# A change to a kernel

A Trainium2 kernel in Tile. Each change is traced through the code before it is run; then its result is given, and at the end why.

## The inputs

From the reference program:

~~~python
D_MODEL = 1024
BATCH = 1
SEQ = 256
DEPTH = 1
MOBA_HEADS = 8
MOBA_HEAD_DIM = 64
MOBA_BLOCK = 256
MOBA_TOPK = 3
MOBA_Q_CHUNK = 16
MOBA_WIDTH = MOBA_HEADS * MOBA_HEAD_DIM
DIFF_HEADS = 4
DIFF_HEAD_DIM = 64
DIFF_Q_BLOCK = 128
DIFF_WIDTH = DIFF_HEADS * 2 * DIFF_HEAD_DIM
N_BRANCHES = 2
IN_COLS = 3 * MOBA_WIDTH + 3 * DIFF_WIDTH + N_BRANCHES * D_MODEL
D_FF = -(-8 * D_MODEL // (3 * 256)) * 256
NORM_EPS = 1e-6
SUBLN_EPS = 1e-5
ALIBI_MAX_BIAS = 8.0
NEG = -1e30
kernel_name = 'hybrid_moba_diffattn_gated_sandwich_block'
_drawn_inputs = setup_inputs
def setup_inputs(seed: int = 0) -> dict:
    key = jax.random.key(seed)
    ks = jax.random.split(key, 17)
    L, D = DEPTH, D_MODEL
    def normal(k, shape, scale):
        return jax.random.normal(k, shape, dtype=jnp.float32) * scale
    def gain(k, n):
        return 1.0 + normal(k, (L, n), 0.05)
    return {
        'x': normal(ks[0], (BATCH, SEQ, D), 1.0),
        'norm_mix_pre_g': gain(ks[1], D),
        'w_in': normal(ks[2], (L, D, IN_COLS), D ** -0.5),
        'w_branch_a': normal(ks[3], (L, MOBA_WIDTH, D), MOBA_WIDTH ** -0.5),
        'w_branch_b': normal(ks[4], (L, DIFF_WIDTH, D), DIFF_WIDTH ** -0.5),
        'lam_q1': normal(ks[5], (L, DIFF_HEAD_DIM), 0.1),
        'lam_k1': normal(ks[6], (L, DIFF_HEAD_DIM), 0.1),
        'lam_q2': normal(ks[7], (L, DIFF_HEAD_DIM), 0.1),
        'lam_k2': normal(ks[8], (L, DIFF_HEAD_DIM), 0.1),
        'diff_subln_g': gain(ks[9], 2 * DIFF_HEAD_DIM),
        'w_out': normal(ks[10], (L, D, D), D ** -0.5),
        'norm_mix_post_g': gain(ks[11], D),
        'norm_ffn_pre_g': gain(ks[12], D),
        'w_gate': normal(ks[13], (L, D, D_FF), D ** -0.5),
        'w_up': normal(ks[14], (L, D, D_FF), D ** -0.5),
        'w_down': normal(ks[15], (L, D_FF, D), D_FF ** -0.5),
        'norm_ffn_post_g': gain(ks[16], D),
    }
def setup_inputs(seed=0):
    import zlib
    import numpy as np
    out = dict(_drawn_inputs(seed))
    spreads = {}
    factors = {}
    for name, (base, spread) in spreads.items():
        noise = np.random.default_rng([zlib.crc32(name.encode()), seed]).standard_normal(out[name].shape)
        drawn = base * np.exp(spread * noise) if base else spread * noise
        out[name] = __import__('jax').numpy.asarray(drawn.astype(out[name].dtype))
    for name, factor in factors.items():
        out[name] = (out[name] * factor).astype(out[name].dtype)
    return out
~~~

## The kernel

This version passes the check below. Parts that the changes do not touch are left out, as marked.

~~~python
import math
from contextlib import ExitStack
import numpy as np
import concourse.bass as bass
import concourse.tile as tile
from concourse import mybir
from concourse.masks import make_identity
from concourse._compat import with_exitstack
import concourse._compat as _compat
def _quiet(msg, *args, **kwargs):
    pass
_compat.warn_once_per_call_stack = _quiet
# ... lines 13 to 17 left out
OP = mybir.AluOpType
AX = mybir.AxisListType
P = 128
D = 1024
S = 256
NT = S // P
KT = D // P
HD = 64
NPAIR = 8
DFF = 2816
NFF = DFF // P
NORM_EPS = 1e-6
SUBLN_EPS = 1e-5
LAM_INIT = 0.8 - 0.6 * math.exp(-0.3 * 0)
MASK = -1e30
AHEAD = 4
WB = 5
RB = 7
NWARM = 8
def _slopes():
    n = 12
    sl = [float(np.float32(2.0 ** (-8.0 * i / n))) for i in range(1, n + 1)]
    diff = [2, 5, 8, 11]
    moba = [i for i in range(n) if i not in diff]
    return [sl[i] for i in moba] + [sl[i] for i in diff]
@with_exitstack
def tile_hybrid_block(
    ctx: ExitStack,
    tc: tile.TileContext,
    x: bass.AP,
    norm_mix_pre_g: bass.AP,
    w_in: bass.AP,
    w_branch_a: bass.AP,
    w_branch_b: bass.AP,
    lam_q1: bass.AP,
    lam_k1: bass.AP,
    lam_q2: bass.AP,
    lam_k2: bass.AP,
    diff_subln_g: bass.AP,
    w_out: bass.AP,
    norm_mix_post_g: bass.AP,
    norm_ffn_pre_g: bass.AP,
    w_gate: bass.AP,
    w_up: bass.AP,
    w_down: bass.AP,
    norm_ffn_post_g: bass.AP,
    out: bass.AP,
):
    nc = tc.nc
    PSUM = bass.MemoryType.PSUM
    ctx.enter_context(tc.manual_schedule())
    const = ctx.enter_context(tc.tile_pool(name="const", bufs=1))
    wpool = ctx.enter_context(tc.tile_pool(name="wpool", bufs=WB))
    work = ctx.enter_context(tc.tile_pool(name="work", bufs=2))
# ... lines 72 to 84 stand in the diff
        return lambda t: t[:, j, :]
    def wide_half(j):
        return lambda t: t[:, 0, j * 512:(j + 1) * 512]
    def col_half(j):
        return lambda t: t[:, :, j * P:(j + 1) * P]
    for g in range(10):
        for kc in range(4):
            r = raw_of(w_in, kc * 2 * P, 2, g * 512, 512)
            granule(("p", g, kc), (r, row_half(0)), (r, row_half(1)), 2)
            halves += [(("p", g, kc), 0), (("p", g, kc), 1)]
    for cc in range(4):
        ra = raw_of(w_branch_a, 0, 4, cc * 256, 256)
        rb = raw_of(w_branch_b, 0, 4, cc * 256, 256)
        for j in range(2):
            granule(("ab", 2 * cc + j), (ra, col_half(j)), (rb, col_half(j)), 8)
    for k in range(KT):
        r = raw_of(w_out, k * P, 1, 0, 1024)
        granule(("z", k), (r, wide_half(0)), (r, wide_half(1)), 2)
    for f2 in range(NFF // 2):
        for nm, w in (("g", w_gate), ("u", w_up)):
            r0 = raw_of(w, 0, 4, f2 * 256, 256)
            r1 = raw_of(w, 4 * P, 4, f2 * 256, 256)
            for j in range(2):
                granule((nm, 2 * f2 + j), (r0, col_half(j)), (r1, col_half(j)), 8)
        for j in range(2):
            r = raw_of(w_down, (2 * f2 + j) * P, 1, 0, 1024)
            granule(("d", 2 * f2 + j), (r, wide_half(0)), (r, wide_half(1)), 2)
    mix_order = [("ab", 0), ("ab", 1), ("ab", 2), ("z", 0), ("ab", 3), ("z", 1), ("ab", 4), ("z", 2), ("ab", 5),
                 ("z", 3), ("ab", 6), ("ab", 7)]
    for n in mix_order:
        halves += [(n, 0), (n, 1)]
    for h in range(2):
        halves += [(("z", k), h) for k in range(4, KT)]
    extra += [(("g", 0), 0), (("g", 0), 1), (("u", 0), 0), (("u", 0), 1)]
    NTAIL = 4
    for f in range(1, NFF):
        halves += [(("g", f), 0), (("g", f), 1), (("u", f), 0), (("u", f), 1)]
        if f <= NFF - NTAIL:
            halves += [(("d", f - 1), 0), (("d", f - 1), 1)]
    for h in range(2):
        halves += [(("d", f), h) for f in range(NFF - NTAIL, NFF)]
    seq = list(halves)
    at = seq.index((("g", 1), 0))
    seq[at:at] = extra
    raw_order = []
    for n, h in seq:
        r = gran[n]["src"][h][0]
        if r not in raw_order:
            raw_order.append(r)
    cur = dict(raw=0, half=0, extra=0)
    def load_raws():
        while cur["raw"] < len(raw_order):
            i = cur["raw"]
            if i >= RB and raw_order[i - RB]["uses"] > 0:
                break
            r = raw_order[i]
            t = wpool.tile([P, 1024], F32, tag="raw", name="wraw", bufs=RB)
# ... lines 142 to 175 stand in the diff
        nc.tensor.matmul(dst, lh, rl, start=False, stop=False)
        nc.tensor.matmul(dst, ll, rh, start=False, stop=stop)
    def split(src, hi, lo, scale=None):
        if scale is None:
            nc.scalar.activation(hi, src, AF.Copy)
            nc.vector.tensor_tensor(lo, src, hi.bitcast(F32), op=OP.subtract)
        else:
            nc.scalar.activation(hi, src, AF.Copy, scale=scale)
            nc.vector.scalar_tensor_tensor(lo, src, scale, hi.bitcast(F32), op0=OP.mult, op1=OP.subtract)
    half_at = {h: i for i, h in enumerate(halves)}
    active = []
    def run(slots, ahead, starts={}):
        need = [max([half_at[h] + 1 for h in s["need"] if h in half_at], default=0) for s in slots]
        for i, s in enumerate(slots):
            split_to(max(need[:i + 1 + ahead(i)], default=0))
            for th in starts.get(i, []):
                active.append(th)
            s["pe"]()
            for f in s.get("post", []):
                f()
            for th in list(active):
                try:
                    next(th)
                except StopIteration:
                    active.remove(th)
    warm = work.tile([P, D], BF16, tag="scr", name="warm", bufs=1)
    nc.vector.memset(warm, 0.0)
    xt = const.tile([P, NT, D], F32, tag="xt", name="xt")
    def load_x(k0, n):
        cs = slice(k0 * P, (k0 + n) * P)
        nc.sync.dma_start(xt[:, :, cs], x[0, :, cs].rearrange("(t p) c -> p t c", p=P))
    def load_raw_parts(i):
        r = raw_order[i]
        t = wpool.tile([P, 1024], F32, tag="raw", name="wraw", bufs=RB)
        r["tile"] = t.rearrange("p (a c) -> p a c", a=r["a"])
        cur["raw"] += 1
        return [lambda a=a: nc.sync.dma_start(r["tile"][:, a, :], r["view"][:, a, :]) for a in range(r["a"])]
    grow = const.tile([17, P], F32, tag="grow", name="grow")
    load_x(0, 1)
    parts = load_raw_parts(0)
# ... lines 216 to 226 left out
    load_raws()
    ident = const.tile([P, P], F32, tag="ident", name="ident")
    make_identity(nc, ident)
    mhalf = const.tile([P, 1], F32, tag="mhalf", name="mhalf")
    nc.gpsimd.memset(mhalf, -0.5)
    ones = const.tile([P, P], F32, tag="ones", name="ones")
    nc.gpsimd.memset(ones, 1.0)
    wb = ps("t")
    for _ in range(NWARM):
        nc.tensor.matmul(wb, warm[:, 0:P], warm[:, 0:512], start=True, stop=True)
    gT = const.tile([P, 17], F32, tag="gT", name="gT")
    def gains(a, b):
        pg = ps("t")
        nc.tensor.transpose(pg[:, 0:b - a], grow[a:b, :], ident[a:b, a:b])
        nc.vector.tensor_copy(gT[:, a:b], pg[:, 0:b - a])
    def rstd(ms, n, eps, pool_tag, second=None):
        e = work.tile([P, 2], F32, tag="rs_e", name="rs_e", bufs=4)
        r = const.tile([P, 2], F32, tag=pool_tag, name=pool_tag) if pool_tag else \
            work.tile([P, 2], F32, tag="rs_r", name="rs_r", bufs=4)
        if second is None:
            nc.vector.tensor_scalar(e[:, 0:n], ms, eps, None, op0=OP.add)
        else:
            nc.vector.scalar_tensor_tensor(e[:, 0:n], ms, eps, second, op0=OP.add, op1=OP.add)
        nc.gpsimd.tensor_tensor(r[:, 0:n], e[:, 0:n], mhalf.to_broadcast([P, n]) if n > 1 else mhalf, op=OP.pow)
        return r
    def mean_sq(src, dst):
        scr = work.tile([P, D], BF16, tag="scr", name="scr", bufs=1)
        nc.scalar.activation(scr, src, AF.Square, scale=1.0 / math.sqrt(D), accum_out=dst)
    def row_bcast(r, dst):
        b = ps("t")
        for t in range(NT):
            dg = work.tile([P, P], F32, tag="dg", name="dg")
            nc.vector.tensor_scalar(dg, ident, r[:, t:t + 1], None, op0=OP.mult)
            nc.tensor.matmul(b[:, t * P:(t + 1) * P], ones, dg, start=True, stop=True)
        nc.vector.tensor_copy(dst, b[:, 0:S])
    hTh = const.tile([P, KT, S], F32R, tag="hTh", name="hTh")
    hTl = const.tile([P, KT, S], F32R, tag="hTl", name="hTl")
    def x_T(k):
        b = ps("s")
        for t in range(NT):
            nc.tensor.transpose(b[:, t * P:(t + 1) * P], xt[:, t, k * P:(k + 1) * P], ident)
        return b
    def x_split(k, b):
        split(b[:, 0:S], hTh[:, k, :], hTl[:, k, :], scale=gT[:, k:k + 1])
    gains(0, 8)
    b0 = x_T(0)
    x_split(0, b0)
    split_to(1)
    b1 = x_T(1)
    x_split(1, b1)
    split_to(2)
    def x_thread():
        for k in range(2, KT):
# ... lines 280 to 285 stand in the diff
    def norm_thread():
        for t in range(NT):
            mean_sq(xt[:, t, :], ms1[:, t:t + 1])
            yield
        rs1.append(rstd(ms1, 2, NORM_EPS, "rs1"))
        yield
        row_bcast(rs1[0], R1)
    slopes = _slopes()
    nd = work.tile([P, S], F32, tag="fv", name="nd")
    nc.gpsimd.iota(nd, pattern=[[1, S]], base=-P, channel_multiplier=-1, allow_small_or_imprecise_dtypes=True)
    bias = const.tile([P, 12, S], F32, tag="bias", name="bias")
    kbd = []
    for p in range(4):
        kbd.append(const.tile([P, 2, S], F32, tag=f"kbd{p}", name=f"kbd{p}"))
        nc.gpsimd.memset(kbd[p], 0.0)
    for h in range(12):
        nc.gpsimd.tensor_scalar(bias[:, h, :], nd, 8.0 * slopes[h], None, op0=OP.mult)
        nc.gpsimd.affine_select(bias[:, h, :], bias[:, h, :], pattern=[[-1, S]], base=P, channel_multiplier=1,
                                compare_op=OP.is_ge, fill=8.0 * MASK)
    lam = const.tile([P, 1], F32, tag="lam", name="lam")
    def small_thread():
        lv = work.tile([P, 4, HD], F32, tag="fv", name="lv")
        for i, v in enumerate((lam_q1, lam_q2, lam_k1, lam_k2)):
            nc.gpsimd.dma_start(lv[:, i, :], bass.AP(tensor=v.tensor, offset=v.offset, ap=[[0, P], [1, HD]]))
        nc.gpsimd.dma_start(grow[8:16, :], norm_ffn_pre_g.rearrange("o (k p) -> (o k) p", p=P))
        nc.gpsimd.dma_start(grow[16:17, :], diff_subln_g)
        for _ in range(4):
            yield
        lp = work.tile([P, 2, HD], F32, tag="lp", name="lp", bufs=1)
        nc.vector.tensor_tensor(lp, lv[:, 0:2, :], lv[:, 2:4, :], op=OP.mult)
        lsum = work.tile([P, 2], F32, tag="rs_e", name="lsum", bufs=4)
        nc.vector.tensor_reduce(lsum, lp, axis=AX.X, op=OP.add)
        lexp = work.tile([P, 2], F32, tag="rs_r", name="lexp", bufs=4)
        nc.scalar.activation(lexp, lsum, AF.Exp)
        yield
        nc.vector.tensor_tensor(lam, lexp[:, 0:1], lexp[:, 1:2], op=OP.subtract)
        nc.vector.tensor_scalar(lam, lam, LAM_INIT, None, op0=OP.add)
        gains(0, 17)
        nc.vector.tensor_scalar(gT[:, 16:17], gT[:, 16:17], 1.0 - LAM_INIT, None, op0=OP.mult)
    qT = {}
    vhl = const.tile([P, 2, NT, 512], F32R, tag="vhl", name="vhl")
    vh, vl = vhl[:, 0, :, :], vhl[:, 1, :, :]
    dv = const.tile([P, NT, 512], F32, tag="dv", name="dv")
    gate = const.tile([P, KT, 2, S], F32, tag="gate", name="gate")
# ... lines 330 to 360 stand in the diff
                n = ("p", g, kc)
                need = [(n, i)] if first and kc < 3 else [(n, 0), (n, 1)]
                post = [lambda c=c: evac(c, acc[c][:, 0:S]) for c in (2 * i, 2 * i + 1)] if kc == 3 else []
                out_.append(dict(pe=lambda kc=kc, i=i: pe(kc, i), need=need, post=post))
        return out_
    def group_N(g, evac):
        acc, out_ = [], []
# ... lines 368 to 378 stand in the diff
                n = ("p", g, kc)
                post = [lambda t=t: evac(t, acc[t])] if kc == 3 else []
                out_.append(dict(pe=lambda kc=kc, t=t: pe(kc, t), need=[(n, 0), (n, 1)], post=post))
        return out_
    yh, yl = {}, {}
    for nm in "ab":
        yh[nm] = const.tile([P, 4, S], F32R, tag=f"yh{nm}", name=f"yh{nm}")
        yl[nm] = const.tile([P, 4, S], F32R, tag=f"yl{nm}", name=f"yl{nm}")
    def maps(p):
        sb, es, rcs = {}, {}, {}
        for t in (1, 0):
            n = P * (t + 1)
            sb[t] = ps("s")
            nc.tensor.matmul(sb[t][:, 0:2 * n], qT[p][:, t * P:(t + 1) * P], kbd[p % 4][:, :, 0:n],
                             start=True, stop=True)
        yield
        for t in (1, 0):
            yield
            n = P * (t + 1)
            e = work.tile([P, 2, S], F32, tag="e", name="e", bufs=4)
            nmx = work.tile([P, 2], F32, tag="nmx", name="nmx", bufs=4)
            sm = work.tile([P, 2], F32, tag="sm", name="sm", bufs=4)
            rc = work.tile([P, 2], F32, tag="rc", name="rc", bufs=4)
            for m in range(2):
                h = 2 * p + m if p < 4 else 8 + p - 4
                nc.vector.tensor_tensor_reduce(e[:, m, 0:n], sb[t][:, m * n:(m + 1) * n], bias[:, h, S - n:S],
                                               op0=OP.add, op1=OP.min, scale=-0.125, scalar=3e38,
                                               accum_out=nmx[:, m:m + 1])
                nc.scalar.activation(e[:, m, 0:n], e[:, m, 0:n], AF.Exp, bias=nmx[:, m:m + 1], scale=-1.0,
                                     accum_out=sm[:, m:m + 1])
            es[t], rcs[t] = e, (rc, sm)
        yield
        return es, rcs
    def moba(p):
        es, rcs = yield from maps(p)
        for t in (1, 0):
            n = P * (t + 1)
            rc, sm = rcs[t]
            nc.vector.reciprocal(rc, sm)
            for m in range(2):
                nc.vector.tensor_scalar(es[t][:, m, 0:n], es[t][:, m, 0:n], rc[:, m:m + 1], None, op0=OP.mult)
            yield
        yield
        pt = []
        for kt in range(NT):
            nq = NT - kt
            b = ps("t" if kt == 0 else "pv")[:, 0:2 * nq * P].rearrange("p (m q) -> p m q", m=2)
            for m in range(2):
                for t in range(kt, NT):
                    nc.tensor.transpose(b[:, m, (t - kt) * P:(t - kt + 1) * P], es[t][:, m, kt * P:(kt + 1) * P],
                                        ident)
            pt.append(b)
        pp = []
        for kt in range(NT):
            yield
            nq = NT - kt
            h = work.tile([P, 2, nq * P], F32R, tag=f"ph{kt}", name="ph", bufs=1)
            l = work.tile([P, 2, nq * P], F32R, tag=f"pl{kt}", name="pl", bufs=1)
            split(pt[kt], h, l)
            pp.append((h, l))
        yield
        yield
        y = ps("pv").rearrange("p (m q) -> p m q", m=2)
        for kt in range(NT):
            mm3(y[:, :, kt * P:S], (vh[:, kt, p * P:(p + 1) * P], vl[:, kt, p * P:(p + 1) * P]), pp[kt],
                start=kt == 0, stop=kt == NT - 1)
        yield
        for m in range(2):
            r = slice(m * HD, (m + 1) * HD)
            split(y[r, m, :], yh["a"][r, p, :], yl["a"][r, p, :])
    def diff(p):
        hd = p - 4
        vs = slice(hd * P, (hd + 1) * P)
        es, rcs = yield from maps(p)
        for t in (1, 0):
            n = P * (t + 1)
# ... lines 455 to 462 stand in the diff
        yield
        b = ps("t")
        nc.tensor.transpose(b[:, 0:P], es[0][:, 0, 0:P], ident)
        nc.tensor.transpose(b[:, P:2 * P], es[1][:, 0, 0:P], ident)
        nc.tensor.transpose(b[:, 2 * P:3 * P], es[1][:, 0, P:S], ident)
        yield
        aT = work.tile([P, 3 * P], F32, tag="ph0", name="aT", bufs=1)
        nc.scalar.activation(aT, b[:, 0:3 * P], AF.Copy)
        yield
        y = ps("pv")
        nc.tensor.matmul(y[:, 0:P], aT[:, 0:P], dv[:, 0, vs], start=True, stop=True)
        nc.tensor.matmul(y[:, P:S], aT[:, P:2 * P], dv[:, 0, vs], start=True, stop=False)
        nc.tensor.matmul(y[:, P:S], aT[:, 2 * P:3 * P], dv[:, 1, vs], start=False, stop=True)
        yield
        ms = work.tile([P, 2], F32, tag="dms", name="dms", bufs=2)
        scr = work.tile([P, P], BF16, tag="scr", name="dscr", bufs=1)
        for t in range(NT):
            nc.scalar.activation(scr, y[:, t * P:(t + 1) * P], AF.Square, scale=1.0 / math.sqrt(2 * HD),
                                 accum_out=ms[:, t:t + 1])
        yield
        r = rstd(ms, 2, SUBLN_EPS, None)
        yield
        yn = work.tile([P, S], F32, tag="pl0", name="yn", bufs=1)
        for t in range(NT):
            nc.vector.tensor_scalar(yn[:, t * P:(t + 1) * P], y[:, t * P:(t + 1) * P], r[:, t:t + 1], None,
                                    op0=OP.mult)
        yield
        yield
        b = ps("t")
        for t in range(NT):
# ... lines 493 to 507 stand in the diff
            try:
                next(th)
            except StopIteration:
                active.remove(th)
    def post_gain(v):
        g = const.tile([P, D], F32, tag="gp", name="gp")
        nc.sync.dma_start(g, bass.AP(tensor=v.tensor, offset=v.offset, ap=[[0, P], [1, D]]))
        return g
    gp1 = post_gain(norm_mix_post_g)
    mTh = const.tile([P, KT, S], F32R, tag="bias", name="mTh")
    mTl = const.tile([P, KT, S], F32R, tag="vhl", name="mTl")
    side = ["s", "s", "t", "pv"]
    def sig(c):
        nc.scalar.activation(gate[:, c, :, :], gate[:, c, :, :], AF.Sigmoid)
    def ab_slots(c):
        bank = []
# ... lines 524 to 548 stand in the diff
        def pe(hf):
            if not zb:
                zb.extend([[ps("acc") for _ in range(2)] for _ in range(NT)])
            for t in range(NT):
                out_part(zb, name, lhs, [k], t, hf, last)
        return [dict(pe=lambda h=h: pe(h), need=[((name, k), h)]) for h in range(2)]
    def z_tail(name, ks, lhs, t, last):
        return [dict(pe=lambda h=h, i=i: out_part(zb, name, lhs, ks[2 * i:2 * i + 2], t, h, last),
# ... lines 557 to 562 stand in the diff
        slots += ab_slots(i) if n == "ab" else z_slots("z", i, m_of, KT - 1)
    def post_norm(zt, gp, zscale=None):
        ms = work.tile([P, 2], F32, tag="pms", name="pms", bufs=2)
        zg = work.tile([P, D], F32, tag="h", name="zg")
        sc = 1.0 / math.sqrt(D)
        if zscale is not None:
            zs = work.tile([P, 1], F32, tag="zs", name="zs")
# ... lines 570 to 585 stand in the diff
    def add_x(xout, zg, r, xin, c0, c1):
        nc.vector.scalar_tensor_tensor(xout[:, c0:c1], zg[:, c0:c1], r[:, 0:1], xin[:, c0:c1], op0=OP.mult, op1=OP.add)
    def x2_T(t, k0, n):
# ... lines 589 to 632 stand in the diff
        mean_sq(xt[:, t, :], ms2[:, t:t + 1])
    rs2 = rstd(ms2, 2, NORM_EPS, "rs1")
    R2 = const.tile([P, S], F32, tag="R1", name="R2")
    gp2 = post_gain(norm_ffn_post_g)
    fT = {}
    def f_of(f):
        return fT[f]
    def ff_act(f, gp_, up_):
        gs = work.tile([P, S], F32, tag="mg", name="gs")
        nc.vector.tensor_tensor(gs, gp_, R2, op=OP.mult)
        nc.scalar.activation(gs, gs, AF.Silu)
        fv = work.tile([P, S], F32, tag="fv", name="fv")
        nc.vector.tensor_tensor(fv, up_, gs, op=OP.mult)
        h = work.tile([P, S], F32R, tag="q", name="fth", bufs=10)
        l = work.tile([P, S], F32R, tag="q", name="ftl", bufs=10)
        split(fv, h, l)
        fT[f] = (h, l)
    def gu_slots(f):
        bank = []
# ... lines 652 to 660 stand in the diff
        return sl
    def r2():
        b = ps("t")
        for t in range(NT):
            nc.tensor.matmul(b[:, t * P:(t + 1) * P], ones, dgs[t], start=True, stop=True)
        nc.vector.tensor_copy(R2, b[:, 0:S])
        ff_act(0, fgs, fu[:, 0:S])
    zb.clear()
    dgs = []
    for t in range(NT):
        dg = work.tile([P, P], F32, tag="dg", name="dg")
        nc.vector.tensor_scalar(dg, ident, rs2[:, t:t + 1], None, op0=OP.mult)
        dgs.append(dg)
    fgs = work.tile([P, S], F32, tag="lp", name="fgs", bufs=1)
    nc.scalar.activation(fgs, fg[:, 0:S], AF.Copy)
    slots = []
    for f in range(1, NFF):
        slots += gu_slots(f)
        if f == 1:
            slots[1]["post"] = [r2]
        if f <= NFF - NTAIL:
            slots += z_slots("d", f - 1, f_of, NFF - 1)
    tail = list(range(NFF - NTAIL, NFF))
    t0 = z_tail("d", tail, f_of, 0, NFF - 1)
    t1 = z_tail("d", tail, f_of, 1, NFF - 1)
    pn = []
# ... lines 687 to 702 stand in the diff
        'diff_subln_g', 'w_out', 'norm_mix_post_g', 'norm_ffn_pre_g', 'w_gate', 'w_up', 'w_down',
        'norm_ffn_post_g']
def kernel(**inputs):
    import concourse.bacc as _bacc
    from concourse.bass_utils import run_bass_kernel_spmd as _run
    nc = _bacc.Bacc("TRN2", target_bir_lowering=False, num_devices=1)
    arrays, args = {}, []
    for name in _INS:
        a = np.ascontiguousarray(inputs[name])
        arrays[f"in_{name}_dram"] = a
        args.append(nc.dram_tensor(f"in_{name}_dram", a.shape, mybir.dt.from_np(a.dtype), kind="ExternalInput").ap())
    args.append(nc.dram_tensor("out_0_dram", (1, S, D), F32, kind="ExternalOutput").ap())
    with tile.TileContext(nc) as tc:
        tile_hybrid_block(tc, *args)
    r = _run(nc, [arrays], core_ids=[0])
    return r.results[0]["out_0_dram"]
~~~

## The check

Each version is built for the chip and then run in the instruction-level simulator with its race detector on. The run must end, and the outputs must be finite and agree with the reference within bounds. A version can fail by a data race, a semaphore race, a deadlock, NaN or inf, wrong values, a read of memory that it has not written, or a refusal by the build. The simulator fills memory that was never written with NaN and refuses most reads of bytes that still belong to an earlier tile. Tile gives a tile its slot at its first write; tiles of one tag take their slots in the order in which the code first writes them, while other ready work may be reordered; a deadlock over slots is found when the kernel is built. The race detector takes semaphore waits and drains, with what follows from them, as order. Queue order serves between TensorE's matmuls and transposes, except in the row-tile case below; on another engine it does not order a compute instruction's write after an earlier compute instruction's read, whatever the distance. It also counts as data races, when nothing orders them, two engines on one PSUM bank and 32-partition quadrant, reads included; two matmuls from different row tiles of one tiling mode into one bank and quadrant; and two Pool instructions in which different Q7 cores both read or both write the same 16 partitions, the cores being counted from each operand's start partition. A wait on an engine's compute instruction covers its earlier compute instructions. Most reads of SBUF or PSUM bytes last written under another tensor's name are refused, padding included.

## Change 1, to the kernel above

~~~diff
--- before.py
+++ after.py
@@ -72,13 +72,13 @@
     psum = ctx.enter_context(tc.tile_pool(name="psum", bufs=1, space=PSUM))
     def ps(tag):
         return psum.tile([P, 512], F32, tag=tag, bufs={"acc": 4, "s": 2}.get(tag, 1), name=tag)
-    raws, gran, halves, extra = [], {}, [], []
+    raws, gran, halves, extra, place = [], {}, [], [], {}
     def raw_of(w, r0, nr, c0, ncol):
         raws.append(dict(view=w[0, r0:r0 + nr * P, c0:c0 + ncol].rearrange("(a p) c -> p a c", p=P),
                          a=nr, c=ncol, uses=0, tile=None))
         return raws[-1]
     def granule(name, h0, h1, a):
-        gran[name] = dict(src=(h0, h1), a=a, done=[False, False], hi=None, lo=None)
+        gran[name] = dict(src=(h0, h1), a=a // 2, hi=None, lo=None)
         for r, _ in (h0, h1):
             r["uses"] += 1
     def row_half(j):
@@ -142,34 +142,31 @@
             r["tile"] = t.rearrange("p (a c) -> p a c", a=r["a"])
             nc.sync.dma_start(r["tile"], r["view"])
             cur["raw"] += 1
-    def split_half(n, h, special=None):
+    def split_half(n, h):
         g = gran[n]
         if g["hi"] is None:
-            if special is None:
+            if n in place:
+                g["hi"], g["lo"] = place[n]()
+            else:
                 hi = wpool.tile([P, 1024], F32R, tag="hi", name="whi")
                 lo = wpool.tile([P, 1024], F32R, tag="lo", name="wlo")
-            else:
-                hi, lo = special
-            g["hi"], g["lo"] = hi, lo
+                g["hi"], g["lo"] = [[t[:, 0:512], t[:, 512:1024]] for t in (hi, lo)]
         r, view = g["src"][h]
         src = view(r["tile"])
-        hs = slice(h * 512, (h + 1) * 512)
-        hi, lo = g["hi"][:, hs], g["lo"][:, hs]
-        if len(src.shape) == 3:
-            hi = hi.rearrange("p (a c) -> p a c", a=src.shape[1])
-            lo = lo.rearrange("p (a c) -> p a c", a=src.shape[1])
+        hi, lo = [t[h].rearrange("p (a c) -> p a c", a=g["a"]) for t in (g["hi"], g["lo"])]
+        if len(src.shape) == 2:
+            hi, lo = hi[:, 0, :], lo[:, 0, :]
         nc.scalar.activation(hi, src, AF.Copy)
         nc.vector.tensor_tensor(lo, src, hi.bitcast(F32), op=OP.subtract)
-        g["done"][h] = True
         r["uses"] -= 1
         load_raws()
     def split_to(n):
         while cur["half"] < min(n, len(halves)):
             split_half(*halves[cur["half"]])
             cur["half"] += 1
-    def W(n):
+    def W(n, h):
         g = gran[n]
-        return (g["hi"].rearrange("p (a c) -> p a c", a=g["a"]), g["lo"].rearrange("p (a c) -> p a c", a=g["a"]))
+        return [t[h].rearrange("p (a c) -> p a c", a=g["a"]) for t in (g["hi"], g["lo"])]
     def mm3(dst, l, r, start, stop):
         (lh, ll), (rh, rl) = l, r
         nc.tensor.matmul(dst, lh, rh, start=start, stop=False)
@@ -280,6 +277,23 @@
             b = x_T(k)
             x_split(k, b)
             yield
+    xg = [work.tile([P, 4, S], F32, tag="h", name="xg") for _ in range(2)]
+    def recon_thread():
+        for k in range(KT):
+            nc.gpsimd.tensor_tensor(xg[k // 4][:, k % 4, :], hTh[:, k, :].bitcast(F32), hTl[:, k, :].bitcast(F32),
+                                    op=OP.add)
+            yield
+    def rescale_thread():
+        for k in range(KT):
+            v = xg[k // 4][:, k % 4, :]
+            nc.vector.tensor_tensor(v, v, R1, op=OP.mult)
+            if k % 2 == 1:
+                continue
+        for k in range(KT):
+            split(xg[k // 4][:, k % 4, :], hTh[:, k, :], hTl[:, k, :])
+            if k % 2 == 1:
+                yield
+                yield
     ms1 = const.tile([P, 2], F32, tag="ms1", name="ms1")
     R1 = const.tile([P, S], F32, tag="R1", name="R1")
     rs1 = []
@@ -330,31 +344,40 @@
     def ev_q(base):
         def f(c, a):
             q = work.tile([P, S], F32, tag="q", name="q", bufs=10)
-            nc.vector.tensor_tensor(q, a, R1, op=OP.mult)
+            if base == 0:
+                nc.vector.tensor_tensor(q, a, R1, op=OP.mult)
+            else:
+                nc.scalar.activation(q, a, AF.Copy)
             qT[base + c] = q
         return f
-    def ev_k(c, a):
-        nc.vector.tensor_tensor(kbd[c][0:HD, 0, :], a[0:HD, :], R1[0:HD, :], op=OP.mult)
-        nc.vector.tensor_tensor(kbd[c][HD:P, 1, :], a[HD:P, :], R1[HD:P, :], op=OP.mult)
+    def ev_k(base):
+        def f(c, a):
+            for m in range(2):
+                r = slice(m * HD, (m + 1) * HD)
+                if base == 0:
+                    nc.vector.tensor_tensor(kbd[c][r, m, :], a[r, :], R1[r, :], op=OP.mult)
+                else:
+                    nc.scalar.activation(kbd[c][r, m, :], a[r, :], AF.Copy)
+        return f
     def ev_mv(t, a):
-        split(a, vh[:, t, :], vl[:, t, :], scale=rs1[0][:, t:t + 1])
+        split(a, vh[:, t, :], vl[:, t, :])
     def ev_dv(t, a):
-        nc.scalar.activation(dv[:, t, :], a, AF.Copy, scale=rs1[0][:, t:t + 1])
+        nc.scalar.activation(dv[:, t, :], a, AF.Copy)
     def ev_gate(base, s):
         def f(c, a):
-            nc.vector.tensor_tensor(gate[:, base + c, s, :], a, R1, op=OP.mult)
+            nc.scalar.activation(gate[:, base + c, s, :], a, AF.Copy)
         return f
     def group_T(g, evac, first=False):
         acc, out_ = [], []
         def pe(kc, i):
             if not acc:
                 acc.extend(ps("acc") for _ in range(4))
-            hi, lo = W(("p", g, kc))
+            w = [W(("p", g, kc), j) if (not first or kc == 3 or j == i) else None for j in range(2)]
             by_k = first and kc < 3
             for c, j in ([(c, i) for c in range(4)] if by_k else
                          [(c, j) for c in (2 * i, 2 * i + 1) for j in range(2)]):
                 k = kc * 2 + j
-                mm3(acc[c][:, 0:S], (hi[:, j, c * P:(c + 1) * P], lo[:, j, c * P:(c + 1) * P]),
+                mm3(acc[c][:, 0:S], [t[:, 0, c * P:(c + 1) * P] for t in w[j]],
                     (hTh[:, k, :], hTl[:, k, :]), start=k == 0, stop=k == KT - 1)
         for kc in range(4):
             for i in range(2):
@@ -368,11 +391,10 @@
         def pe(kc, t):
             if not acc:
                 acc.extend(ps("acc") for _ in range(NT))
-            hi, lo = W(("p", g, kc))
             for j in range(2):
                 k = kc * 2 + j
                 ts_ = slice(t * P, (t + 1) * P)
-                mm3(acc[t], (hTh[:, k, ts_], hTl[:, k, ts_]), (hi[:, j, :], lo[:, j, :]),
+                mm3(acc[t], (hTh[:, k, ts_], hTl[:, k, ts_]), [v[:, 0, :] for v in W(("p", g, kc), j)],
                     start=k == 0, stop=k == KT - 1)
         for kc in range(4):
             for t in range(NT):
@@ -455,8 +477,7 @@
             e = es[t]
             rc, sm = rcs[t]
             nc.vector.reciprocal(rc, sm)
-            nc.vector.tensor_tensor(rc[:, 1:2], rc[:, 1:2], lam, op=OP.mult)
-            nc.vector.tensor_scalar(e[:, 1, 0:n], e[:, 1, 0:n], rc[:, 1:2], None, op0=OP.mult)
+            nc.vector.tensor_scalar(e[:, 1, 0:n], e[:, 1, 0:n], rc[:, 1:2], lam, op0=OP.mult, op1=OP.mult)
             nc.vector.scalar_tensor_tensor(e[:, 0, 0:n], e[:, 0, 0:n], rc[:, 0:1], e[:, 1, 0:n],
                                            op0=OP.mult, op1=OP.subtract)
             yield
@@ -493,15 +514,15 @@
             nc.tensor.transpose(b[:, t * P:(t + 1) * P], yn[:, t * P:(t + 1) * P], ident)
         yield
         split(b[:, 0:S], yh["b"][:, hd, :], yl["b"][:, hd, :], scale=gT[:, 16:17])
-    slots = group_T(0, ev_q(0), first=True) + group_T(1, ev_k) + group_N(2, ev_mv)
-    slots += group_T(3, ev_q(4)) + group_T(4, ev_k) + group_N(5, ev_dv)
+    slots = group_T(0, ev_q(0), first=True) + group_T(1, ev_k(0)) + group_N(2, ev_mv)
+    slots += group_T(3, ev_q(4)) + group_T(4, ev_k(4)) + group_N(5, ev_dv)
     for s in range(2):
         for g in range(2):
             slots += group_T(6 + 2 * s + g, ev_gate(4 * g, s))
-    starts = {0: [x_thread()], 2: [norm_thread()], 8: [small_thread()]}
+    starts = {0: [x_thread()], 2: [norm_thread()], 6: [recon_thread()], 7: [small_thread()], 9: [rescale_thread()]}
     for p in range(4):
-        starts[17 + 7 * p] = [moba(p)]
-        starts[42 + 8 * p] = [diff(4 + p)]
+        starts[17 + 6 * p] = [moba(p)]
+        starts[41 + 7 * p] = [diff(4 + p)]
     run(slots, lambda i: AHEAD if i >= 6 else 1 if i < 3 else 2, starts)
     while active:
         for th in list(active):
@@ -524,25 +545,24 @@
         def pe(s):
             if s == 0:
                 bank.append(ps(side[c % 4]))
-            wh, wl = W(("ab", c))
+            wh, wl = W(("ab", c), s)
             nm = "ab"[s]
             for k in range(4):
-                mm3(bank[0][:, s * S:(s + 1) * S], (wh[:, 4 * s + k, :], wl[:, 4 * s + k, :]),
+                mm3(bank[0][:, s * S:(s + 1) * S], (wh[:, k, :], wl[:, k, :]),
                     (yh[nm][:, k, :], yl[nm][:, k, :]), start=k == 0, stop=k == 3)
         def post():
             pr = work.tile([P, 2, S], F32, tag="e", name="pr", bufs=4)
             nc.vector.tensor_tensor(pr.rearrange("p a q -> p (a q)"), bank[0],
                                     gate[:, c, :, :].rearrange("p a q -> p (a q)"), op=OP.mult)
             mg = work.tile([P, S], F32, tag="mg", name="mg")
-            nc.vector.tensor_tensor(mg, pr[:, 0, :], pr[:, 1, :], op=OP.add)
+            nc.gpsimd.tensor_tensor(mg, pr[:, 0, :], pr[:, 1, :], op=OP.add)
             split(mg, mTh[:, c, :], mTl[:, c, :])
         return [dict(pe=lambda: pe(0), need=[(("ab", c), 0)], post=[lambda: sig(c + 1)] if c + 1 < KT else []),
                 dict(pe=lambda: pe(1), need=[(("ab", c), 1)], post=[post])]
     def out_part(z, name, lhs, ks, t, hf, last):
         ts_ = slice(t * P, (t + 1) * P)
         for k in ks:
-            wh, wl = W((name, k))
-            mm3(z[t][hf], (lhs(k)[0][:, ts_], lhs(k)[1][:, ts_]), (wh[:, hf, :], wl[:, hf, :]),
+            mm3(z[t][hf], (lhs(k)[0][:, ts_], lhs(k)[1][:, ts_]), [v[:, 0, :] for v in W((name, k), hf)],
                 start=k == 0, stop=k == last)
     zb = []
     def z_slots(name, k, lhs, last):
@@ -557,6 +577,18 @@
                      need=[((name, k), h) for k in ks[2 * i:2 * i + 2]]) for h in range(2) for i in range(2)]
     def m_of(k):
         return mTh[:, k, :], mTl[:, k, :]
+    def in_gate(i):
+        def f():
+            t = const.tile([P, 4, 1024], F32R, tag="gate", name="wextra") if i == 0 else in_gate.tile
+            in_gate.tile = t
+            return [[[t[:, 2 * i + v, h * 512:(h + 1) * 512] for h in range(2)] for v in range(2)]][0]
+        return f
+    def in_kbd():
+        t = [const.tile([P, 512], F32R, tag=f"kbd{i}", name="wextra") for i in range(4)]
+        return t[0:2], t[2:4]
+    place[("z", 7)] = in_kbd
+    place[("g", 0)], place[("u", 0)] = in_gate(0), in_gate(1)
+    place[("d", NFF - 2)], place[("d", NFF - 1)] = in_gate(0), in_gate(1)
     sig(0)
     slots = []
     for n, i in mix_order:
@@ -570,16 +602,23 @@
             nc.vector.tensor_scalar(zs, zscale, sc, None, op0=OP.mult)
             sc = zs
         def stat(hf):
-            hs = slice(hf * 512, (hf + 1) * 512)
             scr = work.tile([P, 512], BF16, tag="scr", name="scr", bufs=1)
             nc.scalar.activation(scr, zt[hf], AF.Square, scale=sc, accum_out=ms[:, hf:hf + 1])
+        def gain(hf):
+            hs = slice(hf * 512, (hf + 1) * 512)
             if zscale is None:
                 nc.vector.tensor_tensor(zg[:, hs], zt[hf], gp[:, hs], op=OP.mult)
             else:
                 nc.vector.scalar_tensor_tensor(zg[:, hs], zt[hf], zscale, gp[:, hs], op0=OP.mult, op1=OP.mult)
-        def fin():
-            return rstd(ms[:, 0:1], 1, NORM_EPS, None, second=ms[:, 1:2])
-        return stat, fin, zg
+        def first():
+            stat(0)
+            gain(0)
+        def last():
+            stat(1)
+            r = rstd(ms[:, 0:1], 1, NORM_EPS, None, second=ms[:, 1:2])
+            gain(1)
+            return r
+        return first, last, zg
     h2h = const.tile([P, KT, S], F32R, tag="hTh", name="h2h")
     h2l = const.tile([P, KT, S], F32R, tag="hTl", name="h2l")
     ms2 = const.tile([P, 2], F32, tag="ms1", name="ms2")
@@ -589,44 +628,41 @@
         b = ps("s")
         for k in range(k0, k0 + n):
             nc.tensor.transpose(b[:, (k - k0) * P:(k - k0 + 1) * P], xt[:, t, k * P:(k + 1) * P], ident)
+        ts_ = slice(t * P, (t + 1) * P)
         for k in range(k0, k0 + n):
-            split(b[:, (k - k0) * P:(k - k0 + 1) * P], h2h[:, k, t * P:(t + 1) * P], h2l[:, k, t * P:(t + 1) * P],
-                  scale=gT[:, 8 + k:9 + k])
-    special = const.tile([P, 4, 1024], F32R, tag="gate", name="wfirst")
+            nc.scalar.activation(h2h[:, k, ts_], b[:, (k - k0) * P:(k - k0 + 1) * P], AF.Copy, scale=gT[:, 8 + k:9 + k])
+        for k in range(k0, k0 + n):
+            nc.vector.scalar_tensor_tensor(h2l[:, k, ts_], b[:, (k - k0) * P:(k - k0 + 1) * P], gT[:, 8 + k:9 + k],
+                                           h2h[:, k, ts_].bitcast(F32), op0=OP.mult, op1=OP.subtract)
     def split_extra():
-        n, h = extra[cur["extra"]]
-        i = 0 if n[0] == "g" else 2
-        split_half(n, h, (special[:, i, :], special[:, i + 1, :]))
+        split_half(*extra[cur["extra"]])
         cur["extra"] += 1
     t0 = z_tail("z", [4, 5, 6, 7], m_of, 0, KT - 1)
     t1 = z_tail("z", [4, 5, 6, 7], m_of, 1, KT - 1)
     pn = []
     def norm2(t):
         pn.append(post_norm(zb[t], gp1))
-    t0[0]["post"] = [split_extra]
-    t0[1]["post"] = [split_extra, lambda: norm2(0), lambda: pn[0][0](0)]
-    t0[2]["post"] = [split_extra]
-    t0[3]["post"] = [lambda: pn[0][0](1)]
     def c0():
         r = pn[0][1]()
         for c in range(0, D, 256):
             add_x(xt[:, 0, :], pn[0][2], r, xt[:, 0, :], c, c + 256)
-    t1[0]["post"] = [c0, split_extra]
-    t1[1]["post"] = [lambda: norm2(1), lambda: pn[1][0](0)]
-    t1[2]["post"] = [lambda: x2_T(0, 0, 4)]
-    t1[3]["post"] = [lambda: x2_T(0, 4, 4), lambda: pn[1][0](1)]
+    t0[0]["post"] = [split_extra, split_extra]
+    t0[1]["post"] = [lambda: norm2(0), lambda: pn[0][0](), split_extra]
+    t0[2]["post"] = [split_extra]
+    t0[3]["post"] = [c0]
+    t1[1]["post"] = [lambda: x2_T(0, 0, 2), lambda: x2_T(0, 2, 2), lambda: norm2(1), lambda: pn[1][0]()]
+    t1[2]["post"] = [lambda: x2_T(0, 4, 2), lambda: x2_T(0, 6, 2)]
     slots += t0 + t1
     nmix = len(slots)
     run(slots, lambda i: AHEAD if i < nmix - 8 else 0)
     r = pn[1][1]()
     fg, fu = ps("t"), ps("pv")
-    wg, wu = W(("g", 0)), W(("u", 0))
     for c in range(4):
         add_x(xt[:, 1, :], pn[1][2], r, xt[:, 1, :], c * 256, (c + 1) * 256)
         x2_T(1, 2 * c, 2)
         for k in (2 * c, 2 * c + 1):
-            for b, w in ((fg, wg), (fu, wu)):
-                mm3(b[:, 0:S], (w[0][:, k, :], w[1][:, k, :]), (h2h[:, k, :], h2l[:, k, :]),
+            for b, nm in ((fg, "g"), (fu, "u")):
+                mm3(b[:, 0:S], [v[:, k % 4, :] for v in W((nm, 0), k // 4)], (h2h[:, k, :], h2l[:, k, :]),
                     start=k == 0, stop=k == KT - 1)
         split_to(half_at[(("g", 1), 0)] + c + 1)
     for t in range(NT):
@@ -652,9 +688,9 @@
         def pe(s, h):
             if not bank:
                 bank.append(ps("s"))
-            w = W(("gu"[s], f))
+            w = W(("gu"[s], f), h)
             for k in range(4 * h, 4 * h + 4):
-                mm3(bank[0][:, s * S:(s + 1) * S], (w[0][:, k, :], w[1][:, k, :]), (h2h[:, k, :], h2l[:, k, :]),
+                mm3(bank[0][:, s * S:(s + 1) * S], [v[:, k % 4, :] for v in w], (h2h[:, k, :], h2l[:, k, :]),
                     start=k == 0, stop=k == KT - 1)
         sl = [dict(pe=lambda s=s, h=h: pe(s, h), need=[(("gu"[s], f), h)]) for s in range(2) for h in range(2)]
         sl[3]["post"] = [lambda: ff_act(f, bank[0][:, 0:S], bank[0][:, S:2 * S])]
@@ -687,16 +723,17 @@
     def norm3(t):
         pn.append(post_norm(zb[t], gp2, zscale=rs2[:, t:t + 1]))
     def finish(t):
-        stat, fin, zg = pn[t]
-        r = fin()
-        for c in range(2):
-            for q in range(2):
-                add_x(zg, zg, r, xt[:, t, :], c * 512 + q * 256, c * 512 + q * 256 + 256)
-            nc.sync.dma_start(out[0, t * P:(t + 1) * P, c * 512:(c + 1) * 512], zg[:, c * 512:(c + 1) * 512])
-    t0[1]["post"] = [lambda: norm3(0), lambda: norm3(1), lambda: pn[0][0](0)]
-    t0[3]["post"] = [lambda: pn[0][0](1), lambda: finish(0)]
-    t1[1]["post"] = [lambda: pn[1][0](0)]
-    t1[3]["post"] = [lambda: pn[1][0](1), lambda: finish(1)]
+        first, last, zg = pn[t]
+        r = last()
+        for c in range(4):
+            add_x(zg, zg, r, xt[:, t, :], c * 256, (c + 1) * 256)
+            if c % 2 == 1:
+                hs = slice((c - 1) * 256, (c + 1) * 256)
+                nc.sync.dma_start(out[0, t * P:(t + 1) * P, hs], zg[:, hs])
+    t0[1]["post"] = [lambda: norm3(0), lambda: norm3(1), lambda: pn[0][0]()]
+    t0[3]["post"] = [lambda: finish(0)]
+    t1[1]["post"] = [lambda: pn[1][0]()]
+    t1[3]["post"] = [lambda: finish(1)]
     slots += t0 + t1
     run(slots, lambda i: AHEAD)
 _INS = ['x', 'norm_mix_pre_g', 'w_in', 'w_branch_a', 'w_branch_b', 'lam_q1', 'lam_k1', 'lam_q2', 'lam_k2',
~~~

### Trace

1. Hunks in order.
 - `ps`/`granule`: adds `place`, halves `a`, drops `done`.
 - `split_half`/`W`: `hi`/`lo` become lists of two 512-column halves (tags "hi", "lo", or a placed tile).
 - New `xg` (work, tag "h", two tiles [P,4,S]), `recon_thread` on Pool, `rescale_thread` on Vector and Scalar; both touch `hTh`/`hTl`.
 - Evacuations `ev_q` and `ev_k` lose R1 outside base 0, `ev_gate` loses R1, and `ev_mv` and `ev_dv` lose the `rs1` scale.
 - `group_T`/`group_N` take weights per half.
 - `diff`: `lam` becomes a second pointer scalar.
 - `starts`: 6 for recon, 7 for small, 9 for rescale, 17+6p and 41+7p.
 - `ab_slots`: merge add goes to Pool. `out_part`: per-half weights.
 - `in_gate`, `in_kbd`: weights in tags "gate" and "kbd0..3".
 - `post_norm`, `x2_T`, tail posts, `finish`: reordered.

2. Granule shapes. ("p",g,kc) has a=2, now 1: a half is [P,512] viewed as [P,1,512]; `row_half` gives a 2-D source, so `hi[:, 0, :]` matches. ("ab",c) has 8, now 4: a half is [P,4,128], and `col_half` gives [P,4,128]. ("g",f) is alike, indexed `v[:, k % 4, :]` with half `k // 4`; k=7 gives half 1, row 3. ("z",k) is [P,1,512]. All agree with the operands of `mm3`.

3. `group_T` weights: for first and kc<3, slot i=0 fetches only half 0, and `by_k` uses only j=i. At kc=3 both halves are fetched, with `need=[(n, 0), (n, 1)]`. `w[j]` is never None where used.

4. The running of threads. Per slot, `run` appends the starts, calls `pe` and `post`, then does one `next(th)` for every active thread. `x_thread` starts at slot 0 and handles k=2 at slot 0 through k=7 at slot 5. `norm_thread` starts at slot 2: sums at 2 and 3, `rstd` at 4, `row_bcast(rs1[0], R1)` at 5. So all of `hTh`/`hTl` and R1 have been written before slot 6. A suspicion that recon reads unwritten `hTh` is closed by these counts.

5. Is unscaled h still needed when rescale overwrites it? Group 1 covers slots 8 to 15; slot 9 is kc=1's predecessor, kc=0, i=1, the last use of k=0,1. Rescale splits k=0,1 after slot 9's `pe`. Two yields follow, so k=2,3 are split after slot 11, k=4,5 after 13, k=6,7 after 15. Group 1 therefore multiplies unscaled h throughout, and `ev_k(0)` applies R1. Group 2 begins at 16 with rewritten h, and `ev_mv` applies no scale. The placement of the second loop is consistent.

6. Does rescale's first loop find its inputs? `recon_thread` ends each trip with `yield`, so it does one k per slot: k=0 at slot 6, k=1 at 7, k=2 at 8, k=3 at 9, k=4 at 10, k=7 at 13. The first loop of rescale is
 `nc.vector.tensor_tensor(v, v, R1, op=OP.mult)` followed by `if k % 2 == 1: continue`.
 That `continue` is at the end of the body and yields nothing. Hence the first `next` at slot 9 runs all eight multiplies, then splits k=0 and k=1. Recon stands before rescale in `active` (appended at 6 against 9), so k=3 has been written when the multiplies are issued, but k=4, 5, 6 and 7 have not.

7. Who else writes `xg[1]` before slot 9? `xg[k // 4]` is `xg[1]` only for k≥4. Its first recon write is at slot 10. Before that the only instructions naming it are the multiplies themselves, at k=4 to 7, the first of which reads `xg[1][:, 0, :]` and writes the same bytes. The tile's slot is taken at that write, so the operand read covers bytes nobody has written under this name. The tag "h" otherwise appears as `zg` in `post_norm`, later in the code. The printed lines show no memset. Could the scheduler move recon's k=4 write ahead of the multiply? The multiply precedes it in traced order on the same bytes, a write-after-write dependency (and write-after-read), so Tile keeps the read first. The fault is present on every schedule.

8. What follows if that read were let through: the multiplies for k=4..7 take NaN. At slots 10 to 13 recon overwrites those rows with h lacking R1, and the splits at 13 and 15 take them unscaled. So the NaN would be covered and half of the contraction from group 2 on would lack R1: wrong values would come behind the unwritten read.

9. `diff` tensor_scalar: `rc[:, 1:2]` and `lam` are both fp32 [P,1] pointers; the Trainium skill's VectorE page asks that two such scalars share a dtype, and they do. `lam` is finished by `small_thread`, started at 7: four yields, then at slot 11 the products and `lexp`, at slot 12 `lam`. `diff(4)` starts at 41. Nothing missing here.

10. Kbd reuse between base 0 and base 4. `moba(3)` starts at 35 and issues its `kbd[3]` matmuls in its first step; group 4 evacuates c=2,3 at slot 39. The order of reads before overwrite is kept. `diff(4)` at 41 comes after 39.

11. Placed weights. `in_gate(0)` returns for v=0,1 the halves of rows 0 and 1, `in_gate(1)` rows 2 and 3 of the same tile; the order of `extra`, ("g",0) before ("u",0), sets `in_gate.tile` first. For d20 and d21, d20 precedes d21 in `halves`, so a fresh tile is made. `in_kbd` gives four [P,512] tiles, 2 KiB each, equal to a `kbd` tile's 2·256·4 bytes. Sizes match.

12. Pool add in `ab_slots`: `pr` and `mg` are SBUF, and so are recon's operands; Pool touches no PSUM. The new `stat`/`gain` order in `post_norm` writes `ms[:, 1:2]` in `stat(1)` before `rstd` reads it.

13. Weighing: one certain fault, at slot 9, met early in the run: Vector reads `xg[1]` for k=4..7 before recon has written any of it. Wrong values would only be the sequel. The forecast is a failure by a read of unwritten memory; the NaN fill makes a report as NaN the nearest alternative.

Verdict before the run: it reads memory that it has not written, or goes out of bounds (chance of passing: 3 in 100).

### Result

The version deadlocked.

~~~text
DeadlockException: Deadlock detected!
Tile t_1642 (needed by I-1643, InstMatmult from kernel.py::486) is waiting for a slot of tag 't' (without tag= or offset=, a tile's tag is its name) of pool 'psum' (bufs=1); all of that tag's slots are held by t_1639.
Tile wraw_1674 (needed by I-1675, InstDMACopy from kernel.py::143) is waiting for a slot of tag 'raw' of pool 'wpool' (bufs=7); all of that tag's slots are held by wraw_1334, wraw_1390, wraw_1435, wraw_1482, wraw_1534, wraw_1585, wraw_1623.
If the tiles on a line above must be live at the same time, raise bufs= for their tag or give some of them another tag.
  line 752, in kernel: with tile.TileContext(nc) as tc:
~~~

## Trying a fix

Line 486 is the first transpose in `diff`. That thread holds PSUM tag "t" over its steps 8-9 and 15-16. `starts[41 + 7 * p]` puts `diff(5)` step 15 and `diff(6)` step 8 on slot 62: t_1639 takes two transposes, then I-1643 needs t_1642. The slot returns only after `diff(5)` splits at slot 63. Before that split, Scalar has slot 63's `ev_gate` copies, whose matmuls queue behind I-1643: a cycle. wraw_1674, loaded at slot 64, waits for weight splits behind those copies. Slot 55's collision escapes since slot 56 evacuates nothing. The step must be 8, so the older thread splits before the younger transposes. Separately, trace step 6's early multiplies need pairing with their splits, after `recon_thread` has written both rows.

~~~diff
--- before.py
+++ after.py
@@ -288,8 +288,5 @@
             v = xg[k // 4][:, k % 4, :]
             nc.vector.tensor_tensor(v, v, R1, op=OP.mult)
-            if k % 2 == 1:
-                continue
-        for k in range(KT):
-            split(xg[k // 4][:, k % 4, :], hTh[:, k, :], hTl[:, k, :])
+            split(v, hTh[:, k, :], hTl[:, k, :])
             if k % 2 == 1:
                 yield
@@ -523,5 +520,5 @@
     for p in range(4):
         starts[17 + 6 * p] = [moba(p)]
-        starts[41 + 7 * p] = [diff(4 + p)]
+        starts[41 + 8 * p] = [diff(4 + p)]
     run(slots, lambda i: AHEAD if i >= 6 else 1 if i < 3 else 2, starts)
     while active:
~~~

With starts 41, 49, 57 and 65, each `diff` frees "t" just before the next takes it; "pv", "s" and "e" also fit, and the last split falls into the drain loop. Rescaling pairs at slots 9, 11, 13 and 15 follows recon's rows at 6 to 13 and group 1's last reads, before group 2 at 16. The remaining risk is a further fault in the placed weights or tail, hidden by the build's stop; a pass is likelier. Chance of passing: 83 in 100.

The patched version passed the check.

The run confirms the two edits together, not on a chip; no run tested the pairing of multiplies and splits alone. Both cure faults in the code. Given up are the closer `diff` spacing and multiplies issued ahead of the splits. "The step must be 8" is false: with 7 kept, the second `b = ps("t")` in `diff` could be `ps("pv")`, since `y` is last read on call 13.

## Why change 1 failed

Tag "t" has one slot, from `bufs={"acc": 4, "s": 2}.get(tag, 1)`. Its next tile waits for the old tile's last read, so nothing queued before that read may need work queued behind the new tile's first write. The old spacing of 8 protected this: call 16 of the older thread and call 8 of the younger share a slot, the older first.

The rule for the second fault: a row must be written before it is read in traced order, since Tile orders the accesses as traced. The kernel before the change had no `xg`.

On a chip. The build stops while the instructions are being ordered, so no program exists and nothing reaches a chip.

The trace in hindsight. No step visited the shared PSUM tag. Step 9 took up `diff` but checked `lam` and the start at 41, closing with "Nothing missing here". Step 1 listed `41+7p` without two `diff` threads being stepped side by side. Adding 14 to one start and 7 to the next would have shown both calls in one slot, and for `diff(5)` and `diff(6)`, which meet on slot 62, `kc == 3` in slot 63 shows the `ev_gate` in between.

Steps 6 and 7 hold against the printed code on the early multiplies. That second fault was not run by itself: the build stopped first, and the patched version mends both. Step 13 went wrong in treating slot 9 as the fault met first, though slot deadlocks are found at build.

To carry over. When a change respaces interleaved generator threads that share a tag, count each thread's yields and find where a tile's first write needs a slot whose last use is issued later. That order is not safe if any use of the old tile is work queued behind the new first write, or needs such work through its operands, through a slot that it waits for or through what is queued before it on any engine.
